# A change to a kernel

A Trainium2 kernel in Tile. Each change is traced through the code before it is run; then its result is given, and at the end why.

## The inputs

From the reference program:

~~~python
D_MODEL = 1024
BATCH = 1
SEQ = 1024
DEPTH = 1
PLE_DIM = 256
EPS = 1e-6
NEG = -1e30
GDN_HEADS = 4
GDN_DK = 128
GDN_DV = 128
GDN_CONV = 4
GDN_CHUNK = 64
NSA_HEADS = 8
NSA_GROUPS = 2
NSA_HPG = NSA_HEADS // NSA_GROUPS
NSA_DK = 64
NSA_DV = 64
CMP_LEN = 32
CMP_STRIDE = 16
CMP_HIDDEN = 256
SEL_BLOCK = 64
SEL_TOPN = 16
SEL_QCHUNK = 64
WINDOW = 512
WIN_QBLOCK = 128
FORCED_SCORE = 1e9
D_FF = 2816
FFN_CONV = 3
IN_SPLITS = (
    GDN_HEADS * GDN_DK,
    GDN_HEADS * GDN_DK,
    GDN_HEADS * GDN_DV,
    GDN_HEADS * GDN_DV,
    GDN_HEADS,
    GDN_HEADS,
    NSA_HEADS * NSA_DK,
    NSA_GROUPS * NSA_DK,
    NSA_GROUPS * NSA_DV,
    NSA_GROUPS * NSA_DK,
    NSA_GROUPS * NSA_DV,
    NSA_GROUPS * NSA_DK,
    NSA_GROUPS * NSA_DV,
    NSA_HEADS * 3,
    2 * D_MODEL,
)
D_IN = sum(IN_SPLITS)
kernel_name = 'hybrid_gdn_nsa_convffn_layer'
~~~

The reference program's inputs, by name, type and shape:

~~~text
x: float32 [1, 1024, 1024]
p: float32 [1, 1, 1024, 256]
norm_mix_pre: float32 [1, 1024]
w_in: float32 [1, 1024, 5408]
conv_qkv: float32 [1, 4, 1536]
a_log: float32 [1, 4]
dt_bias: float32 [1, 4]
gdn_norm: float32 [1, 128]
cmp_pos_k: float32 [1, 32, 64]
cmp_w1_k: float32 [1, 2048, 256]
cmp_w2_k: float32 [1, 256, 64]
cmp_pos_v: float32 [1, 32, 64]
cmp_w1_v: float32 [1, 2048, 256]
cmp_w2_v: float32 [1, 256, 64]
w_a2d: float32 [1, 512, 1024]
w_b2d: float32 [1, 512, 1024]
w_o: float32 [1, 1024, 1024]
norm_mix_post: float32 [1, 1024]
norm_ffn_pre: float32 [1, 1024]
w_up: float32 [1, 1024, 5632]
conv_ffn: float32 [1, 3, 5632]
conv_ffn_b: float32 [1, 5632]
w_down: float32 [1, 2816, 1024]
norm_ffn_post: float32 [1, 1024]
w_ple: float32 [1, 256, 1024]
w_ple_gate: float32 [1, 1024, 1024]
norm_ple_post: float32 [1, 1024]
~~~

## The kernel

This version passes the check below. Parts that the changes do not touch are left out, as marked.

~~~python
from contextlib import ExitStack
import concourse.bass as bass
import concourse.tile as tile
from concourse import mybir
from concourse.masks import make_identity
F32 = mybir.dt.float32
F32R = mybir.dt.float32r
AF = mybir.ActivationFunctionType
ALU = mybir.AluOpType
AX = mybir.AxisListType
PSUM = bass.MemoryType.PSUM
DRAM = bass.MemoryType.DRAM
P = 128
SEQ = 1024
NT = SEQ // P
DM = 1024
KD = DM // P
DIN = 5408
EPS = 1e-6
NEG = -1e30
OFF_QA, OFF_KA, OFF_VA, OFF_Z, OFF_BA = 0, 512, 1024, 1536, 2048
OFF_QB, OFF_KCM, OFF_VCM, OFF_KSL, OFF_VSL, OFF_KWI, OFF_VWI, OFF_GN, OFF_MIX = (
    2056, 2568, 2696, 2824, 2952, 3080, 3208, 3336, 3360)
H = 4
NC = 8
DFF = 2816
NF = DFF // P
NH = 8
NCMP = 64
NWO = 5
def rows_to_all(ap, n, offset=0):
    return bass.AP(tensor=ap.tensor, offset=ap.offset + offset, ap=[[0, P], [1, n]])
class Body:
    def __init__(self, tc, io, out, dbg=None, stop=None):
        self.tc, self.nc, self.io, self.out, self.dbg, self.stop = tc, tc.nc, io, out, dbg or {}, stop
        self.nlo = 0
    def pool(self, es, name, bufs=1, side=None, space=None):
        kw = {}
        if side:
            kw["side"] = side
        if space is not None:
            kw["space"] = space
        return es.enter_context(self.tc.tile_pool(name=name, bufs=bufs, **kw))
    def dump(self, name, ap):
        if name in self.dbg:
            self.nc.sync.dma_start(self.dbg[name], ap)
    def lo_of(self, lo, src, hi, eng):
        eng.tensor_sub(lo, src, hi.bitcast(F32))
    def stream(self, src, row0, kt, col0, ncol, lo_eng=None):
        nc, wp = self.nc, self.wp
        w = src.shape[1]
        raw = wp.tile([P, kt, ncol], F32, name="raw", tag="raw", bufs=2)
        nc.sync.dma_start(raw, bass.AP(tensor=src.tensor, offset=src.offset + row0 * w + col0,
                                       ap=[[w, P], [P * w, kt], [1, ncol]]))
        hi = wp.tile([P, kt, ncol], F32R, name="whi", tag="hi", bufs=2)
        lo = wp.tile([P, kt, ncol], F32R, name="wlo", tag="lo", bufs=2)
        nc.scalar.activation(hi, raw, AF.Copy)
        self.lo_of(lo, raw, hi, lo_eng or nc.gpsimd)
        return hi, lo
    def weights(self, pool, src, row0, kt, col0, ncol, tag, bufs=2, pieces=None, lo_eng=None):
        nc = self.nc
        raw = pool.tile([P, kt, ncol], F32, name=f"raw_{tag}", tag=f"raw_{tag}", bufs=bufs)
        w = src.shape[1]
        for c0, c1, n in (pieces or [(0, col0, ncol)]):
            nc.sync.dma_start(raw[:, :, c0:c0 + n], bass.AP(
                tensor=src.tensor, offset=src.offset + row0 * w + c1, ap=[[w, P], [P * w, kt], [1, n]]))
        hi = pool.tile([P, kt, ncol], F32R, name=f"hi_{tag}", tag=f"hi_{tag}", bufs=bufs)
        lo = pool.tile([P, kt, ncol], F32R, name=f"lo_{tag}", tag=f"lo_{tag}", bufs=bufs)
        nc.scalar.activation(hi, raw, AF.Copy)
        self.lo_of(lo, raw, hi, lo_eng or nc.gpsimd)
        return hi, lo
    def mm3(self, ps, lh, ll, rh, rl, start, stop):
        nc = self.nc
        nc.tensor.matmul(ps, lh, rh, start=start, stop=False)
        nc.tensor.matmul(ps, lh, rl, start=False, stop=False)
        nc.tensor.matmul(ps, ll, rh, start=False, stop=stop)
    def rstd_of(self, ss, n, scale, name):
        nc = self.nc
        r = self.small.tile([P, n], F32, name=f"ra_{name}", tag=f"ra{n}", bufs=3)
        nc.vector.tensor_scalar(r, ss, scale, EPS, ALU.mult, ALU.add)
        o = self.small.tile([P, n], F32, name=f"rb_{name}", tag=f"rb{n}", bufs=3)
        nc.gpsimd.tensor_tensor(o, r, self.mhalf[:, 0:n], ALU.pow)
        return o
    def norm_to_T(self, src_t, wbc, hiT, loT, t, work, psp, name, tag="g"):
        nc = self.nc
        xs = work.tile([P, DM], F32, name=f"xs_{name}", tag="ntxs", bufs=2)
        ss = self.small.tile([P, 1], F32, name=f"ss_{name}", tag="ss", bufs=3)
        nc.scalar.activation(xs, src_t, AF.Square, accum_out=ss)
        r = self.rstd_of(ss, 1, 1.0 / DM, name)
        nc.vector.scalar_tensor_tensor(xs, src_t, r, wbc, ALU.mult, ALU.mult)
        self.to_T(xs, hiT, loT, t, psp, name, tag=tag)
    def to_T(self, xs, hiT, loT, t, psp, name, kt=KD, tag="g"):
        nc = self.nc
        for k0 in range(0, kt, 4):
            n = min(4, kt - k0)
            ps = psp.tile([P, 4, P], F32, name=f"pT_{name}", tag=tag)
            for k in range(n):
                nc.tensor.transpose(ps[:, k], xs[:, (k0 + k) * P:(k0 + k + 1) * P], self.ident)
            h = hiT[:, k0:k0 + n, t * P:(t + 1) * P]
            nc.scalar.activation(h, ps[:, 0:n], AF.Copy)
            nc.vector.tensor_sub(loT[:, k0:k0 + n, t * P:(t + 1) * P], ps[:, 0:n], h.bitcast(F32))
    def proj_fm(self, psp, wh, wl, c, uh, ul, kt=KD, tag="pj"):
        ps = psp.tile([P, SEQ], F32, name="pj", tag=tag)
        for th in range(2):
            s = slice(th * 512, th * 512 + 512)
            for k in range(kt):
                self.mm3(ps[:, s], wh[:, k, c:c + P], wl[:, k, c:c + P], uh[:, k, s], ul[:, k, s],
                         k == 0, k == kt - 1)
        return ps
    def run(self):
        nc = self.nc
        with ExitStack() as es:
            self.setup(es)
            self.mixers(es)
            if self.stop == "b":
                self.wes.close()
                self.xes.close()
                return
            self.ffn(es)
    def setup(self, es):
        nc, io = self.nc, self.io
        self.const = c = self.pool(es, "const")
        self.small = self.pool(es, "small")
        self.dr = self.pool(es, "dr", space=DRAM)
        self.wp = self.pool(es, "w")
        self.ident = c.tile([P, P], F32, name="ident")
        make_identity(nc, self.ident)
        self.mhalf = c.tile([P, 64], F32, name="mhalf")
        nc.vector.memset(self.mhalf, -0.5)
        self.ones = c.tile([P, 1], F32, name="ones")
        nc.vector.memset(self.ones, 1.0)
    def load_rows_T(self, pieces, ps_pool, st, dst, tag="g"):
        nc = self.nc
        n0 = 0
        rows = st.tile([P, P], F32, name="rows", tag="rows", bufs=2)
        for ap, n in pieces:
            nc.scalar.dma_start(rows[n0:n0 + n], bass.AP(tensor=ap.tensor, offset=ap.offset, ap=[[P, n], [1, P]]))
            n0 += n
        ps = ps_pool.tile([P, 4, P], F32, name="prow", tag=tag)
        nc.tensor.transpose(ps[:, 0, 0:n0], rows[0:n0], self.ident[0:n0, 0:n0])
        nc.vector.tensor_copy(dst, ps[:, 0, 0:n0])
    def dram2d(self, name, rows, cols):
        t = self.io[name]
        return bass.AP(tensor=t.tensor, offset=t.offset, ap=[[cols, rows], [1, cols]])
    def mixers(self, es_out):
# ... lines 146 to 149 left out
        self.vv = keep.tile([P, NT, 256], F32, name="vv")
        self.sg = keep.tile([P, NT, 32], F32, name="sg")
        self.sgm = keep.tile([P, NT, 28], F32, name="sgm")
        self.cvw = keep.tile([P, 81], F32, name="cvw")
        ges = ExitStack()
        qkvp = self.pool(ges, "qkv")
        self.qkv = [qkvp.tile([P, H, SEQ], F32, name=f"{n}T") for n in "qkv"]
# ... lines 157 to 163 left out
        uh = up.tile([P, KD, SEQ], F32R, name="uh")
        ul = up.tile([P, KD, SEQ], F32R, name="ul")
        yes = ExitStack()
        cy = self.pool(yes, "cy", side="right")
        gates_d = self.dr.tile([20, P, SEQ], F32, name="gates_d")
        ya_d = self.dr.tile([H, P, SEQ], F32, name="ya_d")
        with ExitStack() as e2:
            sp = self.pool(e2, "ws")
            xw = self.pool(e2, "xw")
            wbc = sp.tile([P, DM], F32, name="wbc")
            for t in range(NT):
                x = xw.tile([P, DM], F32, name="xt", tag="xt", bufs=2)
                nc.sync.dma_start(x, io["x"][0, t * P:(t + 1) * P, :])
                if t == 0:
                    nc.scalar.dma_start(wbc, rows_to_all(io["norm_mix_pre"], DM))
                    wsh, wsl = self.weights(sp, win, 0, KD, 0, 288, "ws", 1, pieces=[
                        (0, OFF_VSL, 128), (128, OFF_VWI, 152), (280, OFF_BA, 8)], lo_eng=nc.vector)
                    self.load_rows_T([(io["conv_qkv"], 48), (io["cmp_pos_k"], 16), (io["cmp_pos_v"], 16),
                                      (io["gdn_norm"], 1)], self.psg, sp, self.cvw)
                self.norm_to_T(x, wbc, uh, ul, t, xw, self.psg, f"u{t}")
                ps = self.psg.tile([P, 512], F32, name="psm", tag="g")
# ... lines 185 to 189 left out
        def run_all(gen):
            for _ in gen:
                pass
        pss = {}
        def norms(i):
            if i % 4 == 0:
                pss[0] = self.psgt("pss")
            sq = cy.tile([P, SEQ], F32, name="sq", tag="y", bufs=2)
            nc.scalar.activation(sq, qkvT[i], AF.Square)
            for c in range(NC):
                j = c * H + i % 4
                nc.tensor.matmul(pss[0][:, 0, j:j + 1], sq[:, c * P:(c + 1) * P], self.ones, start=True, stop=True)
            if i == 7:
                self.gp = self.g1 = self.pool(ges, "gdn")
# ... lines 204 to 207 left out
        def conv(n, i):
            wh, wl = self.stream(win, 0, KD, i * P, P)
            ps = self.proj_fm(psJ[n % 2], wh, wl, 0, uh, ul)
            yield
            y = cy.tile([P, SEQ], F32, name="y", tag="y", bufs=2)
            cwt = lambda j: self.cvw[:, j * 12 + i:j * 12 + i + 1]
            nc.scalar.activation(y, ps, AF.Copy, scale=cwt(3))
            for j in (2, 1, 0):
                d = 3 - j
                nc.vector.scalar_tensor_tensor(y[:, d:], ps[:, 0:SEQ - d], cwt(j), y[:, d:], ALU.mult, ALU.add)
            nc.scalar.activation(qkvT[i], y, AF.Silu)
        order = [4, 5, 6, 7, 0, 1, 2, 3, 8, 9, 10, 11]
        inv = None
        for n, i in enumerate(order):
            cv = conv(n, i)
            next(cv)
            if n and order[n - 1] < 8:
                norms(order[n - 1])
            if order[n - 1] == 7:
# ... lines 227 to 234 left out
        def project(off, evac):
            wh, wl = self.stream(win, 0, KD, off, P)
            for th in range(2):
                s = slice(th * 512, th * 512 + 512)
                ps = psF.tile([P, 512], F32, name="pj", tag="f")
                for k in range(KD):
                    self.mm3(ps, wh[:, k], wl[:, k], uh[:, k, s], ul[:, k, s], k == 0, k == KD - 1)
                    if k == 3:
                        yield
                evac(ps, s)
                yield
        def gate_tile(n):
            def evac(ps, s):
                y = cw.tile([P, 512], F32, name="yz", tag="yz", bufs=2)
                nc.scalar.activation(y, ps, AF.Silu if n < 4 else AF.Copy)
                nc.sync.dma_start(gates_d[n][:, s], y)
            return project(OFF_Z + n * P if n < 4 else OFF_MIX + (n - 4) * P, evac)
        def gates():
            for n in range(4, 20):
                yield from gate_tile(n)
# ... lines 255 to 258 left out
        NG = 8
        self.gdn_prep(0)
        nfill = 0
        for c in range(NC):
            at = self.gdn_scan(c, gates_d, ya_d)
            if c + 1 < NC:
                at = at, self.gdn_prep(c + 1)
            else:
                at = at, at
            while nfill < 4 * NG * (c + 1) // NC:
# ... lines 269 to 274 left out
        self.qb = nsar.tile([P, 4, SEQ], F32, name="qb")
        self.kk = [nsar.tile([P, SEQ], F32, name=f"kk{i}") for i in range(2)]
        self.khc = nsar.tile([P, 2, NCMP], F32R, name="khc")
        self.klc = nsar.tile([P, 2, NCMP], F32R, name="klc")
        self.vsc = nsar.tile([P, 2, P], F32R, name="vsc")
# ... lines 280 to 285 left out
        self.cmr = [cp.tile([P, 2, SEQ // 2], F32, name=f"cm{i}") for i in range(2)]
        def cm_evac(n):
            def evac(ps, s):
                o = s.start // 2
                for g in range(2):
                    for l in range(2):
                        nc.scalar.activation(self.cmr[n][l * 64:l * 64 + 64, g, o:o + 256],
                                             ps[g * 64:g * 64 + 64, l::2], AF.Copy)
            return evac
        def q_tile(i):
            def evac(ps, s):
                for hf in range(2):
                    r = slice(hf * 64, hf * 64 + 64)
                    nc.scalar.activation(self.qb[r, i, s], ps[r], AF.Copy, scale=float(2.0 ** (2 * i + hf + 1) / 8.0))
            return project(OFF_QB + i * P, evac)
        for n, off in enumerate((OFF_KCM, OFF_VCM)):
            run_all(project(off, cm_evac(n)))
        for n, off in enumerate((OFF_KSL, OFF_KWI)):
            run_all(project(off, lambda ps, s: nc.scalar.activation(self.kk[n][:, s], ps, AF.Copy)))
        def first_q():
            for i in range(2):
                yield from q_tile(i)
        fq = first_q()
        for at in self.compress():
# ... lines 310 to 317 left out
        self.psf = self.pool(nes, "psf", 1, space=PSUM)
        pa, pes, aes = [], ExitStack(), ExitStack()
        def a_part():
            ues.close()
            psA = self.pool(pes, "psA", 2, space=PSUM, side="right")
            pa.append(self.pool(pes, "pa", side="right").tile([P, KD, SEQ], F32, name="pa"))
            yah, yal = self.load_ya(aes, ya_d)
            wa = self.dram2d("w_a2d", 512, DM)
            for f in range(KD):
                if f % 2 == 0:
                    wh, wl = self.stream(wa, 0, 4, f * P, 2 * P)
                cs = slice(f % 2 * P, f % 2 * P + P)
                for th in range(2):
                    s = slice(th * 512, th * 512 + 512)
                    ps = psA.tile([P, 512], F32, name="pa_", tag="f")
                    for k in range(4):
                        self.mm3(ps, wh[:, k, cs], wl[:, k, cs], yah[:, k, s], yal[:, k, s], k == 0, k == 3)
                    nc.scalar.activation(pa[0][:, f, s], ps, AF.Copy)
                    yield
        yb = []
        def yb_T(pr, c0):
            ps = self.pst.tile([P, 4, P], F32, name="pyb", tag="t")
            for c in range(c0, c0 + 4):
                nc.tensor.transpose(ps[:, c - c0], self.qb[:, pr, c * P:(c + 1) * P], self.ident)
            cs = slice(c0 * P, c0 * P + 512)
            p2 = ps.rearrange("p a b -> p (a b)")
            nc.scalar.activation(yb[0][:, pr, cs], p2, AF.Copy)
            nc.vector.tensor_sub(yb[1][:, pr, cs], p2, yb[0][:, pr, cs].bitcast(F32))
        def under():
            for i in range(2, 4):
                yield from q_tile(i)
            yield from filler
            yield from a_part()
            aes.close()
            yp = self.pool(pes, "yb", side="right")
            yb.extend(yp.tile([P, 4, SEQ], F32R, name=n) for n in ("ybh", "ybl"))
            for pr, c0 in ((0, 0), (1, 0), (0, 4), (1, 4), (2, 0), (3, 0)):
                yb_T(pr, c0)
                yield 1
        todo = under()
        n_work = 5 * (8 + 4 * (16 - NG) + 16) + 6
        cost = lambda i, br: (i + 2 if br == 1 else min(i + 1, 5)) + 1
        total = 4 * sum(cost(i, br) for i in range(NT) for br in (1, 2))
        items = [(g, i, pr, br) for g in range(2) for i in range(NT) for pr in range(2) for br in (1, 2)]
        done_c = done_w = 0
        prev = None
        for it in items:
            g, i, pr, br = it
            if (g, i, pr) == (1, 0, 0):
                self.nsa_group(1, br)
            if (pr, br) == (0, 1):
                self.nsa_q(g, i)
            at = self.nsa_front(*it)
            if prev:
                self.nsa_back(*prev)
            prev = it
            done_c += cost(i, br)
            while done_w < n_work * done_c // (total * 1.0):
                with tc.issue_after(at):
                    done_w += next(todo, None) or 5
        self.nsa_back(*prev)
        run_all(todo)
        pa = pa[0]
        n2.close()
        for i in range(4):
            self.dump(f"yb{i}", self.qb[:, i])
        ybh, ybl = yb
        gpl = self.pool(pes, "gt", side="right")
        wbd = self.dram2d("w_b2d", 512, DM)
        wb = [self.stream(wbd, 0, 4, 0, 2 * P, lo_eng=nc.vector)]
        def gate(n, f, s):
            gt = gpl.tile([P, 512], F32, name="gt", tag="gt", bufs=6)
            nc.sync.dma_start(gt, gates_d[4 + 8 * n + f][:, s])
            nc.scalar.activation(gt, gt, AF.Sigmoid)
            return gt
        for pr in (2, 3):
            yb_T(pr, 4)
        nes.close()
        mes.close()
        xes = self.xes = ExitStack()
        mxp = self.pool(xes, "mx")
        mxh = self.mxh = mxp.tile([P, KD, SEQ], F32R, name="mxh")
        mxl = self.mxl = mxp.tile([P, KD, SEQ], F32R, name="mxl")
        wes = self.wes = ExitStack()
        self.open_wo(wes)
        pm2 = self.pool(pes, "pm2", 6, space=PSUM, side="right")
        for f0 in range(0, KD, 2):
            if f0:
                wb = [self.stream(wbd, 0, 4, f0 * P, 2 * P, lo_eng=nc.vector)]
            for th, f in ((0, f0), (0, f0 + 1), (1, f0), (1, f0 + 1)):
                cs = slice(f % 2 * P, f % 2 * P + P)
                s = slice(th * 512, th * 512 + 512)
                ga, gb = gate(0, f, s), gate(1, f, s)
                nc.vector.tensor_mul(ga, ga, pa[:, f, s])
                ps = pm2.tile([P, 512], F32, name="pab", tag="ab")
                for k in range(4):
                    self.mm3(ps, wb[0][0][:, k, cs], wb[0][1][:, k, cs], ybh[:, k, s], ybl[:, k, s], k == 0, k == 3)
                nc.vector.tensor_mul(gb, ps, gb)
                nc.vector.tensor_add(ga, ga, gb)
                nc.scalar.activation(mxh[:, f, s], ga, AF.Copy)
                self.lo_of(mxl[:, f, s], ga, mxh[:, f, s], nc.vector if f0 == KD - 2 else nc.gpsimd)
        for f in range(KD):
            self.dump(f"mh{f}", mxh[:, f].bitcast(F32))
        pes.close()
    def load_ya(self, es, ya_d):
        nc = self.nc
        yp = self.pool(es, "ya", side="right")
        yah = yp.tile([P, 4, SEQ], F32R, name="yah")
        yal = yp.tile([P, 4, SEQ], F32R, name="yal")
        for h in range(H):
            for th in range(2):
                s = slice(th * 512, th * 512 + 512)
                yt = yp.tile([P, 512], F32, name="yt", tag="yt", bufs=2)
                nc.sync.dma_start(yt, ya_d[h][:, s])
                nc.scalar.activation(yah[:, h, s], yt, AF.Copy)
                self.lo_of(yal[:, h, s], yt, yah[:, h, s], nc.gpsimd)
        return yah, yal
    def psgt(self, name):
        return self.psg.tile([P, H, P], F32, name=name, tag="g")
    def bc(self, ap, n=P):
        return ap.unsqueeze(2).to_broadcast([P, ap.shape[1], n])
    def gdn_small(self, kss):
        nc, io, gp = self.nc, self.io, self.gp
        n = NC * H
        tmp = gp.tile([P, 4 * P], F32, name="small", tag="o")
        self.ntmp = 0
        def t32(name, w=n):
            self.ntmp += w
            return tmp[:, self.ntmp - w:self.ntmp]
        def k32(name):
            return gp.tile([P, n], F32, name=name)
        al = t32("al", H)
        nc.sync.dma_start(al, rows_to_all(io["a_log"], H))
        db = t32("db", H)
        nc.sync.dma_start(db, rows_to_all(io["dt_bias"], H))
        triu = gp.tile([P, P], F32, name="triu", tag="u")
        nc.gpsimd.memset(triu, 1.0)
        nc.gpsimd.affine_select(out=triu, in_=triu, pattern=[[1, P]], compare_op=ALU.is_ge, fill=0.0, base=0,
                                channel_multiplier=-1)
        v3 = lambda t: t.rearrange("p (c h) -> p c h", h=H)
        hb = lambda t: t.unsqueeze(1).to_broadcast([P, NC, H])
        sgm = self.sgm
        nc.scalar.activation(sgm, self.sg[:, :, 0:28], AF.Exp, scale=-1.0)
        nc.vector.tensor_scalar(sgm, sgm, 1.0, None, ALU.add)
        nc.vector.reciprocal(sgm, sgm)
        beta = k32("beta")
        nc.vector.tensor_copy(v3(beta), sgm[:, :, 24:28])
        a = t32("a")
# ... lines 466 to 488 left out
        ps = self.psgt("pgc")
        nc.tensor.matmul(ps[:, 0, 0:n], triu, g, start=True, stop=True)
        gc = self.gc = k32("gc")
        nc.vector.tensor_copy(gc, ps[:, 0, 0:n])
# ... lines 493 to 495 left out
        self.rows_d = self.dr.tile([2 * n, P], F32, name="rows_d")
# ... lines 497 to 499 left out
        rows = gp.tile([n, 2, P], F32, name="rows", tag="E")
# ... lines 501 to 506 left out
    def rsqrt(self, ss, name):
        nc, n = self.nc, NC * H
        r = self.gp.tile([P, n], F32, name=name + "s")
        nc.vector.tensor_scalar(r, ss, EPS, None, ALU.add)
        o = self.gp.tile([P, n], F32, name=name)
        nc.gpsimd.tensor_tensor(o, r, self.mhalf[:, 0:n], ALU.pow)
        return o
    def row4(self, r, c, tag, bufs):
        t = self.g1.tile([P, H, P], F32, name=f"row{r}", tag=tag, bufs=bufs)
        a = self.rows_d
        self.nc.sync.dma_start(t.rearrange("p h k -> p (h k)"), bass.AP(
            tensor=a.tensor, offset=a.offset + (r * NC * H + c * H) * P, ap=[[0, P], [1, H * P]]))
        return t
    def decay(self, c, gr, causal):
        nc = self.nc
        E = self.g1.tile([P, H, P], F32, name="E", tag="E", bufs=1)
        for h in range(H):
            nc.vector.tensor_scalar(E[:, h], gr[:, h], self.gc[:, c * H + h:c * H + h + 1], 0.0, ALU.subtract,
                                    ALU.min if causal else ALU.max)
        if causal:
            nc.gpsimd.affine_select(out=E, in_=E, pattern=[[0, H], [1, P]], compare_op=ALU.is_ge, fill=NEG, base=0,
                                    channel_multiplier=-1)
        nc.scalar.activation(E, E, AF.Exp, scale=1.0 if causal else -1.0)
        return E
    def chunk(self, i0, c):
        return self.qkv[i0][:, :, c * P:(c + 1) * P]
    def mm4(self, ps, lhs, rhs):
        for h in range(H):
            self.last_mm = self.nc.tensor.matmul(ps[:, h], lhs[:, h], rhs[:, h], start=True, stop=True).ins
        return ps
    def gdn_inverse32(self):
        nc, gp, n, hn = self.nc, self.gp, NC * H, NC * H // 2
        self.ld = self.dr.tile([NC, P, H, P], F32, name="ld")
        self.xd = self.dr.tile([2, n * 4, 32, 32], F32, name="xd")
        self.blk = blk = gp.tile([P, 4, H, P], F32, name="blk")
        Ls, X = [blk[:, 2 * i:2 * i + 2].rearrange("p a h k -> p (a h k)").rearrange("p (i j) -> p i j", j=32)
                 for i in range(2)]
        tmp = gp.tile([P, 256], F32, name="tmp", tag="T1")
        for hf in range(2):
            for c in range(hf * NC // 2, (hf + 1) * NC // 2):
# ... lines 547 to 550 left out
                E = self.decay(c, gr, False)
                pk = self.mm4(self.psgt("pkk"), k, k)
                L = self.g1.tile([P, H, P], F32, name="L", tag="Z", bufs=2)
# ... lines 554 to 566 left out
            X_ = X[pp]
# ... lines 568 to 582 left out
    def gdn_prep(self, c):
        nc, g1 = self.nc, self.g1
        cs = slice(c * H, (c + 1) * H)
        def sb(name, bufs=1, tag=None):
            return g1.tile([P, H, P], F32, name=name, tag=tag or name, bufs=bufs)
# ... lines 588 to 597 left out
        Z = sb("Z", 2)
        nc.scalar.activation(Z, self.mm4(self.psgt("pz1"), L1, DT), AF.Copy)
        at = self.last_mm
        TT = sb("TT")
# ... lines 602 to 604 left out
        kt = g1.tile([P, H], F32, name="kt", tag="kt", bufs=2)
        nc.vector.tensor_sub(kt, gr[:, :, P - 1], self.gc[:, cs])
        nc.scalar.activation(kt, kt, AF.Exp)
        E = self.decay(c, gr, True)
        nc.scalar.activation(gr, gr, AF.Exp)
        gl = g1.tile([P, H], F32, name="gl", tag="gl", bufs=2)
# ... lines 611 to 635 left out
    def gdn_scan(self, c, z_d, ya_d):
# ... lines 637 to 640 left out
        def sb(name, bufs=1, tag=None):
            return g1.tile([P, H, P], F32, name=name, tag=tag or name, bufs=bufs)
        def pst(name):
            return self.psh.tile([P, H, P], F32, name=name, tag="h")
        pu = pst("pu")
        for h in range(H):
            at = nc.tensor.matmul(pu[:, h], T2[:, h], vb[:, h], start=True, stop=c == 0).ins
            if c:
                at = nc.tensor.matmul(pu[:, h], wn[:, h], S[:, h], start=False, stop=True).ins
        u = sb("u")
        nc.scalar.activation(u, pu, AF.Copy)
        if c < NC - 1:
            pS = self.mm4(pst("pS"), ktl, u)
            Sn = sb("S", 2)
            if c:
                for h in range(H):
                    nc.vector.scalar_tensor_tensor(Sn[:, h], S[:, h], gl[:, h:h + 1], pS[:, h], ALU.mult, ALU.add)
            else:
                nc.vector.tensor_copy(Sn, pS)
            self.S = Sn
        po = pst("po")
        for h in range(H):
            if c:
                nc.tensor.matmul(po[:, h], q[:, h], S[:, h], start=True, stop=False)
            nc.tensor.matmul(po[:, h], qk[:, h], u[:, h], start=c == 0, stop=True)
        o = sb("o")
        nc.vector.tensor_mul(o, po, self.bc(self.rq[:, cs]))
        if "oraw" in self.dbg:
            nc.sync.dma_start(self.dbg["oraw"].rearrange("p (h c k) -> p h c k", h=4, c=8)[:, :, c], o)
        oss = g1.tile([P, H], F32, name="oss", tag="oss", bufs=2)
        for h in range(H):
            jk = g1.tile([P, P], mybir.dt.bfloat16, name="jk", tag="jk", bufs=2)
            nc.scalar.activation(jk, o[:, h], AF.Square, accum_out=oss[:, h:h + 1])
        r = self.rstd_of(oss, H, 1.0 / P, f"o{c}")
        nc.vector.tensor_mul(o, o, self.bc(r))
        pt = pst("poT")
# ... lines 677 to 684 left out
    def nsa_setup(self, es):
        nc, io = self.nc, self.io
        npl = es
        iota = lambda t, pat, base: nc.gpsimd.iota(t, pattern=pat, base=base, channel_multiplier=-1,
                                                   allow_small_or_imprecise_dtypes=True)
        def below(t, pat, base):
            nc.gpsimd.affine_select(out=t, in_=t, pattern=[[-s, m] for s, m in pat], compare_op=ALU.is_ge, fill=NEG,
                                    base=-base, channel_multiplier=1)
        D = self.Dsl = npl.tile([P, SEQ], F32, name="Dsl")
        iota(D, [[1, SEQ]], -(SEQ - P))
        below(D, [[1, SEQ]], -(SEQ - P))
        W = self.Dwi = npl.tile([P, 640], F32, name="Dwi")
# ... lines 697 to 700 left out
        C = self.Dcm = npl.tile([P, NT, NCMP], F32, name="Dcm")
        pat = [[-P, NT], [16, NCMP]]
        iota(C, pat, 31)
        below(C, pat, 31)
        nc.vector.memset(C[:, :, NCMP - 1], NEG)
        self.val = npl.tile([P, 1], F32, name="val")
# ... lines 707 to 709 left out
        self.nslope = npl.tile([P, NH], F32, name="nslope")
        for h in range(NH):
            nc.vector.memset(self.nslope[:, h:h + 1], -(2.0 ** -(h + 1)))
    def compress(self):
        nc, io = self.nc, self.io
        npl = self.pool(self.ces, "cmp")
        for n, s in enumerate("kv"):
            w1 = io[f"cmp_w1_{s}"]
            ph = [self.pss.tile([P, 2, NCMP], F32, name="ph", tag="s") for _ in range(2)]
            for m0 in range(0, 16, 2):
                wt = npl.tile([P, 2, 256], F32, name="w1t", tag="w1t", bufs=2)
                nc.sync.dma_start(wt, bass.AP(tensor=w1.tensor, offset=w1.offset + m0 * P * 256,
                                              ap=[[256, P], [P * 256, 2], [1, 256]]))
                for m in (m0, m0 + 1):
                    X = npl.tile([P, 2, 63], F32, name="cx", tag="cx", bufs=2)
# ... lines 725 to 731 left out
            hT = npl.tile([P, 2, 2, NCMP], F32, name="hT", tag="hT", bufs=1)
# ... lines 733 to 735 left out
            w2 = npl.tile([P, 2, 2, 64], F32, name="w2t", tag="w2t", bufs=1)
# ... lines 737 to 740 left out
            pc = self.pst.tile([P, 2, NCMP], F32, name="pc", tag="t")
# ... lines 742 to 746 left out
            else:
                h2 = npl.tile([P, 4, 2, NCMP], F32, name="h2", tag="h2", bufs=1)
# ... lines 749 to 757 left out
    def nsa_group(self, g, br):
        nc, npl = self.nc, self.nsar
        if g == 0 and br == 1:
            self.kst, self.vst = {}, {}
        kst = self.kst[br] = npl.tile([P, 2, SEQ], F32R, name=f"kst{br}", tag=f"kst{br}", bufs=1)
# ... lines 763 to 768 left out
        vst = self.vst[br] = npl.tile([P, NT, P], F32R, name=f"vst{br}", tag=f"vst{br}", bufs=1)
# ... lines 770 to 773 left out
    def nsa_q(self, g, i):
        nc, npl = self.nc, self.np_
        cols = slice(i * P, i * P + P)
        qs = self.qs = npl.tile([P, 2, 2, P], F32R, name="qs", tag="qs", bufs=2)
        qv = self.qb[:, 2 * g:2 * g + 2, cols]
        for o in range(2):
            a, b = slice(o * 64, o * 64 + 64), slice(64 - o * 64, 128 - o * 64)
            nc.scalar.activation(qs[a, :, o], qv[a], AF.Copy)
            self.lo_of(qs[b, :, o], qv[a], qs[a, :, o], nc.gpsimd)
    def span(self, i, br):
        kb0 = 0 if br == 1 else max(0, i - 4)
        return kb0, i + 1 - kb0
    def nsa_front(self, g, i, pr, br):
# ... lines 787 to 789 left out
        if br == 1:
            mx, nm, rs = [npl.tile([P, 3, 2], F32, name=n, tag=n, bufs=3) for n in ("mx", "nm", "rs")]
            Pc = npl.tile([P, 2, NCMP], F32, name="Pc", tag="Pc", bufs=2)
            self.pairs[h0, i] = st = dict(mx=mx, nm=nm, rs=rs, Pc=Pc)
        else:
            st = self.pairs[h0, i]
        mx, nm, rs = st["mx"], st["nm"], st["rs"]
        def softmax(br, Pt, nk, keys, bias):
            for hh in range(2):
                for c0 in range(0, nk, 512):
                    n = min(512, nk - c0)
                    ps = self.pss.tile([P, 512], F32, name="ps", tag="s")
                    kh, kl = keys(c0, n)
                    nc.tensor.matmul(ps[:, 0:n], qs[:, hh], kh, start=True, stop=False)
                    self.last_mm = nc.tensor.matmul(ps[:, 0:n], qs[:, hh], kl, start=False, stop=True).ins
                    m = mx[:, br, hh:hh + 1]
                    nc.vector.tensor_tensor_reduce(out=Pt[:, hh, c0:c0 + n], in0=ps[:, 0:n], in1=bias[:, c0:c0 + n],
                                                   op0=ALU.add, op1=ALU.max, scale=1.0,
                                                   scalar=m if c0 else -3e38, accum_out=m)
            nc.vector.tensor_mul(nm[:, br], mx[:, br], self.nslope[:, h0:h0 + 2])
            for hh in range(2):
# ... lines 811 to 813 left out
        nk = nb * P
        bias = self.Dsl[:, (7 - i) * P:] if br == 1 else self.Dwi[:, 640 - nk:]
        Pt = st[br] = npl.tile([P, 2, SEQ], F32, name="Pt", tag="Pt", bufs=3)
        softmax(br, Pt, nk, lambda c0, n: [self.kst[br][:, j, kb0 * P + c0:kb0 * P + c0 + n] for j in range(2)],
                bias)
        if br == 1:
            softmax(0, st["Pc"], NCMP, lambda c0, n: (self.khc[:, g], self.klc[:, g]), self.Dcm[:, i])
        return self.last_mm
    def nsa_back(self, g, i, pr, br):
# ... lines 823 to 827 left out
        po = self.pso.tile([P, 2, P], F32, name="po", tag="o")
        for b0 in range(0, nb, 2):
            m = min(2, nb - b0)
            pt = self.pst.tile([P, 2, 2, P], F32, name="pt", tag="t")
# ... lines 832 to 834 left out
            Th = npl.tile([P, 2, 2, P], F32R, name="Th", tag="Th", bufs=2)
            Tl = npl.tile([P, 2, 2, P], F32R, name="Tl", tag="Tl", bufs=2)
            nc.scalar.activation(Th[:, 0:m], pt[:, 0:m], AF.Copy)
            nc.vector.tensor_sub(Tl[:, 0:m], pt[:, 0:m], Th[:, 0:m].bitcast(F32))
            for b in range(m):
                vs = self.vst[br][:, kb0 + b0 + b]
                nc.tensor.matmul(po, vs, Th[:, b], start=b0 + b == 0, stop=False)
                nc.tensor.matmul(po, vs, Tl[:, b], start=False, stop=b0 + b == nb - 1)
        if br == 1:
            pf = st["pf"] = self.psf.tile([P, 3, 2, 64], F32, name="pf", tag="f")
            pt = self.pst.tile([P, 2, 2, P], F32, name="ptc", tag="t")
            nc.tensor.transpose(pt[:, 0, 0], st["Pc"].rearrange("p a b -> p (a b)"), self.ident)
            Tc = npl.tile([P, 2, P], F32R, name="Tc", tag="Tc", bufs=1)
# ... lines 848 to 856 left out
        ob = npl.tile([64, 2, P], F32, name="ob", tag="ob", bufs=2)
        nc.scalar.activation(ob, po[64:128], AF.Copy)
        oT = npl.tile([P, P], F32, name="oT", tag="oT", bufs=2)
# ... lines 860 to 864 left out
        sc = npl.tile([P, 3, 2], F32, name="sc", tag="sc", bufs=2)
# ... lines 866 to 870 left out
        tm = npl.tile([P, 3, 2, 64], F32, name="tm", tag="tm", bufs=2)
# ... lines 872 to 875 left out
    def post(self, ps, wbc, res, dst, name, junk=None):
        nc = self.nc
        ss = self.small.tile([P, 1], F32, name=f"ss_{name}", tag="ss", bufs=3)
        nc.scalar.activation(dst if junk is None else junk, ps, AF.Square, accum_out=ss)
        r = self.rstd_of(ss, 1, 1.0 / DM, name)
        nc.vector.scalar_tensor_tensor(dst, ps, r, wbc, ALU.mult, ALU.mult)
        nc.vector.tensor_add(dst, dst, res)
    def resident(self, pool, w, ks):
        nc, a, out = self.nc, self.io[w], []
        for k in ks:
            raw = self.wp.tile([P, DM], F32, name="raw", tag="raw", bufs=2)
            nc.sync.dma_start(raw, bass.AP(tensor=a.tensor, offset=a.offset + k * P * DM, ap=[[DM, P], [1, DM]]))
            hi = pool.tile([P, DM], F32R, name=f"{w}h{k}")
            lo = pool.tile([P, DM], F32R, name=f"{w}l{k}")
            nc.scalar.activation(hi, raw, AF.Copy)
            self.lo_of(lo, raw, hi, (nc.vector, nc.gpsimd)[k % 2])
            out.append((hi, lo))
        return out
    def open_wo(self, es):
        self.wo = self.resident(self.pool(es, "woA"), "w_o", range(NWO))
    def token_mm(self, ps, lh, ll, w, s, half=None):
        n = len(w)
        for k in range(n) if half is None else (range(NWO), range(NWO, n))[half]:
            for hf in range(2):
                c = slice(hf * 512, hf * 512 + 512)
                self.mm3(ps[:, c], lh[:, k, s], ll[:, k, s], w[k][0][:, c], w[k][1][:, c], k == 0, k == n - 1)
    def ffn(self, es_out):
        nc, io = self.nc, self.io
        h1d = self.dr.tile([NT, P, DM], F32, name="h1d")
        hes = ExitStack()
        jes = ExitStack()
        psd = self.pool(hes, "psd", 4, space=PSUM)
        psJ = self.pool(jes, "psJ2", 2, space=PSUM, side="right")
        mxh, mxl = self.mxh, self.mxl
        wp = self.pool(self.wes, "woB")
        self.wo += self.resident(wp, "w_o", range(NWO, KD))
        wpost = wp.tile([P, DM], F32, name="wpost")
        nc.scalar.dma_start(wpost, rows_to_all(io["norm_mix_post"], DM))
        wpre = wp.tile([P, DM], F32, name="wpre")
        nc.scalar.dma_start(wpre, rows_to_all(io["norm_ffn_pre"], DM))
        pw = {}
        def product(t, half):
            if half == 0:
                pw[t] = psJ.tile([P, DM], F32, name="pwo", tag="pj")
            self.token_mm(pw[t], mxh, mxl, self.wo, slice(t * P, t * P + P), half)
        for half in range(2):
            for t in range(2):
                product(t, half)
        for t in range(NT):
            s = slice(t * P, t * P + P)
            x = wp.tile([P, DM], F32, name="x2", tag="x2", bufs=2)
            nc.sync.dma_start(x, io["x"][0, s, :])
            h1 = wp.tile([P, DM], F32, name="h1", tag="h1", bufs=2)
            self.post(pw.pop(t), wpost, x, h1, f"h1{t}")
            nc.sync.dma_start(h1d[t], h1)
            self.dump(f"h1{t}", h1)
            if t + 2 < NT:
                for half in range(2):
                    product(t + 2, half)
            self.norm_to_T(h1, wpre, mxh, mxl, t, wp, psd, f"hn{t}", tag="d")
        self.wes.close()
        self.up_down(hes, jes, mxh, mxl, psJ, psd, h1d)
    def up_down(self, hes, jes, hnh, hnl, psJ, psd, h1d):
        nc, io = self.nc, self.io
        wup, wdn = self.dram2d("w_up", DM, 2 * DFF), self.dram2d("w_down", DFF, DM)
        fp = self.pool(hes, "facc", side="right")
        facc = fp.tile([P, NT, DM], F32, name="facc")
        cv = fp.tile([P, 4, 2 * NF], F32, name="cv")
        ap_ = self.pool(hes, "act", side="right")
        cp = self.pool(jes, "convp")
        for j in range(2):
            pcs = [(io["conv_ffn"][0, 2 * j], 2 * NF), (io["conv_ffn"][0, 1] if j == 0 else io["conv_ffn_b"], 2 * NF)]
            self.load_rows_T(pcs, psd, cp, cv[:, 2 * j:2 * j + 2].rearrange("p a b -> p (a b)"), tag="d")
        def conv(ps, c, tag):
            y = cp.tile([P, SEQ], F32, name=f"y{tag}", tag=f"y{tag}", bufs=2)
            nc.scalar.activation(y, ps, AF.Identity, scale=cv[:, 2, c:c + 1], bias=cv[:, 3, c:c + 1])
            for j in (1, 0):
                d = 2 - j
                nc.vector.scalar_tensor_tensor(y[:, d:], ps[:, 0:SEQ - d], cv[:, j, c:c + 1], y[:, d:], ALU.mult,
                                               ALU.add)
            return y
        def up(f, half):
            wh, wl = self.stream(wup, 0, KD, half * DFF + f * P, P)
            y = conv(self.proj_fm(psJ, wh, wl, 0, hnh, hnl), half * NF + f, "gv"[half])
            if half == 0:
                nc.scalar.activation(y, y, AF.Gelu_apprx_tanh)
            return y
        def gated(f, yg, yv, lo_eng):
            nc.vector.tensor_mul(yv, yg, yv)
            ah = ap_.tile([P, SEQ], F32R, name="ah", tag="ah", bufs=3)
            al = ap_.tile([P, SEQ], F32R, name="al", tag="al", bufs=3)
            nc.scalar.activation(ah, yv, AF.Copy)
            self.lo_of(al, yv, ah, lo_eng)
            raw = self.wp.tile([P, DM], F32, name="raw", tag="raw", bufs=2)
            nc.sync.dma_start(raw, wdn[f * P:(f + 1) * P, :])
            wdh = ap_.tile([P, DM], F32R, name="wdh", tag="wdh", bufs=2)
            wdl = ap_.tile([P, DM], F32R, name="wdl", tag="wdl", bufs=2)
            nc.scalar.activation(wdh, raw, AF.Copy)
            self.lo_of(wdl, raw, wdh, nc.gpsimd)
            return ah, al, wdh, wdl
        def down(prs, first):
            for t in range(NT):
                s = slice(t * P, t * P + P)
                for hf in range(2):
                    c = slice(hf * 512, hf * 512 + 512)
                    ps = psd.tile([P, 512], F32, name="pd", tag="d")
                    for i, (ah, al, wdh, wdl) in enumerate(prs):
                        self.mm3(ps, ah[:, s], al[:, s], wdh[:, c], wdl[:, c], i == 0, i == len(prs) - 1)
                    if first:
                        nc.scalar.activation(facc[:, t, c], ps, AF.Copy)
                    else:
                        nc.vector.tensor_add(facc[:, t, c], facc[:, t, c], ps)
        groups = [(f, f + 1) for f in range(0, NF - 2, 2)] + [(NF - 2,), (NF - 1,)]
        prs, first = [], True
        for grp in groups:
            if grp[0] == NF - 2:
                self.ple_early(hes)
            nxt = []
            for f in grp:
                yg = up(f, 0)
                if f == grp[0] and prs and f < NF - 1:
                    down(prs, first)
                    first = False
                yv = up(f, 1)
                nxt.append(gated(f, yg, yv, nc.vector if f == NF - 1 else nc.gpsimd))
            if f == NF - 1:
                down(prs, False)
            prs = nxt
        jes.close()
        self.xes.close()
        self.ple(hes, prs, down, facc, ap_, psd, h1d)
    def ple_early(self, hes):
        self.ple_es = ExitStack()
        self.pa = self.pool(self.ple_es, "pleA", side="right")
        self.we = self.resident(self.pa, "w_ple", range(2))
    def ple(self, hes, prs, down, facc, ap_, psd, h1d):
        nc, io = self.nc, self.io
        es = ExitStack()
        pp = self.pool(es, "ple")
        psE = self.pool(es, "psE", 4, space=PSUM, side="right")
        down(prs, False)
        wg = self.resident(pp, "w_ple_gate", range(KD))
        wf = pp.tile([P, DM], F32, name="wf")
        nc.scalar.dma_start(wf, rows_to_all(io["norm_ffn_post"], DM))
        wl_ = pp.tile([P, DM], F32, name="wl_")
        nc.scalar.dma_start(wl_, rows_to_all(io["norm_ple_post"], DM))
        a = slice(0, P)
        pes, hs = {}, {}
        def inp(t):
            pa = self.pa
            pt = pa.tile([P, 256], F32, name="pt", tag="pt", bufs=1)
            nc.sync.dma_start(pt, io["p"][0, 0, t * P:t * P + P, :])
            ph = pa.tile([P, 2, P], F32R, name="ph", tag="ph", bufs=1)
            pl = pa.tile([P, 2, P], F32R, name="pl", tag="pl", bufs=1)
            self.to_T(pt, ph, pl, 0, psd, f"p{t}", kt=2, tag="d")
            pe = pes[t] = ap_.tile([P, DM], F32, name="pe", tag="ah", bufs=3)
            for hf in range(2):
                c = slice(hf * 512, hf * 512 + 512)
                ps = psd.tile([P, 512], F32, name="pi", tag="d")
                for k, (wh, wl) in enumerate(self.we):
                    self.mm3(ps, ph[:, k], pl[:, k], wh[:, c], wl[:, c], k == 0, k == 1)
                nc.scalar.activation(pe[:, c], ps, AF.Copy)
        def res(t):
            h1 = self.wp.tile([P, DM], F32, name="h1r", tag="hi", bufs=2)
            nc.sync.dma_start(h1, h1d[t])
            jk = ap_.tile([P, DM], F32, name="jk", tag="wdh", bufs=2)
            self.post(facc[:, t], wf, h1, facc[:, t], f"h2{t}", jk)
        def turn(t):
            hh = ap_.tile([P, KD, P], F32R, name="hh", tag="al", bufs=3)
            hl = ap_.tile([P, KD, P], F32R, name="hl", tag="wdl", bufs=2)
            self.to_T(facc[:, t], hh, hl, 0, psd, f"h{t}", tag="d")
            hs[t] = hh, hl
        def out(t):
            hh, hl = hs.pop(t)
            e = self.wp.tile([P, DM], F32, name="e", tag="lo", bufs=2)
            jk = ap_.tile([P, DM], F32, name="jk", tag="wdh", bufs=2)
            ss = self.small.tile([P, 2], F32, name="sse", tag="sse", bufs=2)
            cs = [slice(hf * 512, hf * 512 + 512) for hf in range(2)]
            for hf, c in enumerate(cs):
                ps = psE.tile([P, 512], F32, name="pg", tag="e")
                for k, (wh, wl) in enumerate(wg):
                    self.mm3(ps, hh[:, k], hl[:, k], wh[:, c], wl[:, c], k == 0, k == KD - 1)
                nc.scalar.activation(e[:, c], ps, AF.Sigmoid)
                nc.vector.tensor_mul(e[:, c], e[:, c], pes[t][:, c])
                nc.scalar.activation(jk[:, c], e[:, c], AF.Square, accum_out=ss[:, hf:hf + 1])
            r0 = self.small.tile([P, 2], F32, name="r0", tag="r0", bufs=2)
            nc.vector.tensor_scalar(r0[:, 0:1], ss[:, 0:1], 1.0 / DM, EPS, ALU.mult, ALU.add)
            nc.vector.scalar_tensor_tensor(r0[:, 0:1], ss[:, 1:2], 1.0 / DM, r0[:, 0:1], ALU.mult, ALU.add)
            nc.gpsimd.tensor_tensor(r0[:, 1:2], r0[:, 0:1], self.mhalf[:, 0:1], ALU.pow)
            for hf, c in enumerate(cs if t == NT - 1 else [slice(0, DM)]):
                nc.vector.scalar_tensor_tensor(e[:, c], e[:, c], r0[:, 1:2], wl_[:, c], ALU.mult, ALU.mult)
                (nc.gpsimd if t == NT - 1 and hf == 0 else nc.vector).tensor_add(e[:, c], e[:, c], facc[:, t, c])
                (nc.scalar, nc.sync)[hf].dma_start(self.out[0, t * P:t * P + P, c], e[:, c])
        inp(0)
        res(0)
        inp(1)
        turn(0)
        res(1)
        for t in range(NT):
            if t + 1 < NT:
                turn(t + 1)
            if t + 2 < NT:
                inp(t + 2)
                res(t + 2)
            out(t)
        es.close()
        self.ple_es.close()
        hes.close()
_INS = ['x', 'p', 'norm_mix_pre', 'w_in', 'conv_qkv', 'a_log', 'dt_bias', 'gdn_norm', 'cmp_pos_k', 'cmp_w1_k',
        'cmp_w2_k', 'cmp_pos_v', 'cmp_w1_v', 'cmp_w2_v', 'w_a2d', 'w_b2d', 'w_o', 'norm_mix_post', 'norm_ffn_pre',
        'w_up', 'conv_ffn', 'conv_ffn_b', 'w_down', 'norm_ffn_post', 'w_ple', 'w_ple_gate', 'norm_ple_post']
def kernel(**inputs):
    import numpy as np
    import concourse.bacc as bacc
    from concourse.bass_utils import run_bass_kernel_spmd
    nc = bacc.Bacc("TRN2", target_bir_lowering=False, num_devices=1)
    arrays, io = {}, {}
    for name in _INS:
        a = np.ascontiguousarray(inputs[name])
        arrays[f"in_{name}"] = a
        io[name] = nc.dram_tensor(f"in_{name}", a.shape, mybir.dt.from_np(a.dtype), kind="ExternalInput").ap()
    out = nc.dram_tensor("out_0", (1, SEQ, DM), F32, kind="ExternalOutput").ap()
    with tile.TileContext(nc, schedule_with_timeline_sim=True) as tc:
        Body(tc, io, out).run()
    r = run_bass_kernel_spmd(nc, [arrays], core_ids=[0])
    return r.results[0]["out_0"]
~~~

## The check

Each version is built for the chip and then run in the instruction-level simulator with its race detector on. The run must end, and the outputs must be finite and agree with the reference within bounds. A version can fail by a data race, a semaphore race, a deadlock, NaN or inf, wrong values, a read of memory that it has not written, or a refusal by the build. The simulator fills memory that was never written with NaN and refuses most reads of bytes that still belong to an earlier tile. Tile gives a tile its slot at its first write; tiles of one tag take their slots in the order in which the code first writes them, while other ready work may be reordered; a deadlock over slots is found when the kernel is built.

## Change 1, to the kernel above

~~~diff
--- before.py
+++ after.py
@@ -403,7 +403,7 @@
         pm2 = self.pool(pes, "pm2", 6, space=PSUM, side="right")
         for f0 in range(0, KD, 2):
             if f0:
-                wb = [self.stream(wbd, 0, 4, f0 * P, 2 * P, lo_eng=nc.vector)]
+                wb = [self.stream(wbd, 0, 4, f0 * P, 2 * P)]
             for th, f in ((0, f0), (0, f0 + 1), (1, f0), (1, f0 + 1)):
                 cs = slice(f % 2 * P, f % 2 * P + P)
                 s = slice(th * 512, th * 512 + 512)
@@ -973,8 +973,8 @@
             nc.scalar.activation(wdh, raw, AF.Copy)
             self.lo_of(wdl, raw, wdh, nc.gpsimd)
             return ah, al, wdh, wdl
-        def down(prs, first):
-            for t in range(NT):
+        def down(prs, first, ts=range(NT)):
+            for t in ts:
                 s = slice(t * P, t * P + P)
                 for hf in range(2):
                     c = slice(hf * 512, hf * 512 + 512)
@@ -985,35 +985,30 @@
                         nc.scalar.activation(facc[:, t, c], ps, AF.Copy)
                     else:
                         nc.vector.tensor_add(facc[:, t, c], facc[:, t, c], ps)
-        groups = [(f, f + 1) for f in range(0, NF - 2, 2)] + [(NF - 2,), (NF - 1,)]
-        prs, first = [], True
-        for grp in groups:
-            if grp[0] == NF - 2:
+        prs = []
+        for f0 in range(0, NF, 2):
+            if f0 == NF - 2:
                 self.ple_early(hes)
             nxt = []
-            for f in grp:
+            for f in (f0, f0 + 1):
                 yg = up(f, 0)
-                if f == grp[0] and prs and f < NF - 1:
-                    down(prs, first)
-                    first = False
+                if f == f0 and prs:
+                    down(prs, f0 == 2)
                 yv = up(f, 1)
                 nxt.append(gated(f, yg, yv, nc.vector if f == NF - 1 else nc.gpsimd))
-            if f == NF - 1:
-                down(prs, False)
             prs = nxt
         jes.close()
         self.xes.close()
-        self.ple(hes, prs, down, facc, ap_, psd, h1d)
+        self.ple(hes, lambda t: down(prs, False, (t,)), facc, ap_, psd, h1d)
     def ple_early(self, hes):
         self.ple_es = ExitStack()
         self.pa = self.pool(self.ple_es, "pleA", side="right")
         self.we = self.resident(self.pa, "w_ple", range(2))
-    def ple(self, hes, prs, down, facc, ap_, psd, h1d):
+    def ple(self, hes, down, facc, ap_, psd, h1d):
         nc, io = self.nc, self.io
         es = ExitStack()
         pp = self.pool(es, "ple")
         psE = self.pool(es, "psE", 4, space=PSUM, side="right")
-        down(prs, False)
         wg = self.resident(pp, "w_ple_gate", range(KD))
         wf = pp.tile([P, DM], F32, name="wf")
         nc.scalar.dma_start(wf, rows_to_all(io["norm_ffn_post"], DM))
@@ -1028,7 +1023,8 @@
             ph = pa.tile([P, 2, P], F32R, name="ph", tag="ph", bufs=1)
             pl = pa.tile([P, 2, P], F32R, name="pl", tag="pl", bufs=1)
             self.to_T(pt, ph, pl, 0, psd, f"p{t}", kt=2, tag="d")
-            pe = pes[t] = ap_.tile([P, DM], F32, name="pe", tag="ah", bufs=3)
+            pe = pes[t] = pa.tile([P, DM], F32, name="pe", tag="pe", bufs=2) if t % 2 else ap_.tile(
+                [P, DM], F32, name="pe", tag="ah", bufs=3)
             for hf in range(2):
                 c = slice(hf * 512, hf * 512 + 512)
                 ps = psd.tile([P, 512], F32, name="pi", tag="d")
@@ -1066,16 +1062,20 @@
                 nc.vector.scalar_tensor_tensor(e[:, c], e[:, c], r0[:, 1:2], wl_[:, c], ALU.mult, ALU.mult)
                 (nc.gpsimd if t == NT - 1 and hf == 0 else nc.vector).tensor_add(e[:, c], e[:, c], facc[:, t, c])
                 (nc.scalar, nc.sync)[hf].dma_start(self.out[0, t * P:t * P + P, c], e[:, c])
-        inp(0)
-        res(0)
-        inp(1)
-        turn(0)
+        for t in range(3):
+            inp(t)
+        for t in range(NT):
+            down(t)
+            if t == 1:
+                res(0)
+                turn(0)
         res(1)
         for t in range(NT):
             if t + 1 < NT:
                 turn(t + 1)
+            if t + 3 < NT:
+                inp(t + 3)
             if t + 2 < NT:
-                inp(t + 2)
                 res(t + 2)
             out(t)
         es.close()
~~~

### Trace

1. The diff, hunk by hunk.
- Mixer tail: `self.stream(wbd, ...)` for f0 > 0 loses `lo_eng=nc.vector`, so the `wlo` subtraction goes to GpSimd (SBUF tiles of pool `w`).
- `down` gains `ts=range(NT)`, selecting which t rows of `facc` are accumulated. It touches `psd` tag `d`.
- Groups become eleven pairs. The singles (20,) and (21,) merge into one pair, so the last `prs` holds two quadruples of `ah`, `al`, `wdh`, `wdl`.
- `ple` receives a one-argument `down`, and the whole-range call at its head goes.
- `inp`: odd t takes `pe` from `pleA` (new tag `pe`, two slots, [P, 1024] F32); even t stays on `ap_` tag `ah`.
- Opening of `ple`: inp(0..2), then down(0..7) with res(0) and turn(0) after down(1). In the loop, `inp(t + 3)` replaces `inp(t + 2)`.

2. Mixer tail. `self.lo_of(lo, raw, hi, lo_eng or nc.gpsimd)` now takes GpSimd with `raw`, `hi.bitcast(F32)` and `lo`, all SBUF tiles. The Trainium skill (PSUM page) bars GpSimd only from PSUM operands, so this is legal. Tags `raw`, `hi`, `lo` and their order do not change, and Tile orders the accesses.

3. The up/down loop. f0 = 0: `prs` is empty, so no `down`; two `gated` calls fill `wdh` slots with f = 0, 1. f0 = 2: `up(2, 0)`, then `down(prs, f0 == 2)` with first=True copies into every `facc` tile, then `gated(2)` takes the freed `wdh` slot. A middle trip, f0 = 10: `down` consumes 8 and 9 and adds to `facc`, then gated(10) and gated(11). The last, f0 = 20: `down` consumes 18 and 19, then gated(20) and gated(21). All pairs up to 19 are consumed, and 20, 21 remain in `prs`. The lambda in `lambda t: down(prs, False, (t,))` reads `prs = nxt`, which is (20, 21). `facc` was initialised at f0 = 2. The sums are complete if all down(t) run.

4. Is there room for `pe` with two slots? The peak is the last trip of the loop, with `convp` and `mx` still open. Bytes per partition: `mxh`, `mxl` 65536; `facc` 32768; `cv` 704; `act` ten tiles of 4096 = 40960; `w` six of 4096 = 24576; `convp` 1024 + 16384 = 17408; `pleA` 16384 for `we`, 3072 for `pt`, `ph`, `pl`, 8192 for `pe` = 27648. These make 209600. `const` (about 800) and `small` (19 padded slots, about 608) bring it to about 211008. The Trainium skill's SBUF page gives about 208 KiB usable, 212992. About 1,800 bytes remain, assuming the partly unseen mixer pools are closed by then. In `ple` proper, `mx` and `convp` (82944) go and `ple` takes 65536 + 8192 = 73728, which is smaller. PSUM: `psd` 4 banks and `psE` 4 banks, with `psJ2` closed; 8 in all.

5. Slots at entry to `ple`. Tag `ah`, three slots: f = 20, 21 live, one free (19 was last read by the down in trip f0 = 20). Tag `al`, three slots: likewise one free. Tag `wdh`, two slots: 20 and 21, none free. Tag `wdl`, two slots: 20 and 21, none free. The four live pairs are read by every down(t), t = 0..7, so their release waits for the matmuls of down(7).

6. inp(0) takes the free `ah` slot for pe0. inp(1) takes a `pleA` slot. inp(2) asks for an `ah` slot: holders are f = 20, 21 and pe0. pe0 is read in out(0), later; f = 20 is released after down(7). So the two `nc.scalar.activation(pe[:, c], ps, AF.Copy)` of inp(2) cannot run until down(7) is through. Does this alone stop everything? Its two `pi` tiles hold two of the four `psd` banks. `pd` tiles of down can cycle through the other two, since slots come from a free pool. Taken alone, the wait is slow but can end.

7. The next placement: after down(1) come `res(0)` and `turn(0)`. res(0) runs
`jk = ap_.tile([P, DM], F32, name="jk", tag="wdh", bufs=2)` and
`self.post(facc[:, t], wf, h1, facc[:, t], ...)`. In `post` the first line is `nc.scalar.activation(dst if junk is None else junk, ps, AF.Square, accum_out=ss)`, the first write of `jk`. It needs a `wdh` slot. Both belong to f = 20 and 21, and the remaining readers are `wdh[:, c]` in down(2)..down(7). So the Square waits for down(7).

8. What hangs on that Square? `ss` feeds `rstd_of`, whose `r` feeds `scalar_tensor_tensor(dst, ps, r, wbc, ...)` writing `facc[:, 0]`, then the add of `res`. `turn(0)` calls `to_T(facc[:, t], hh, hl, 0, psd, f"h{t}", tag="d")`, and `nc.tensor.transpose(ps[:, k], xs[...], self.ident)` reads that `facc[:, 0]`. So the first write of both `pT_h0` tiles, tag `d` of `psd`, waits on the Square.

9. Can down(2) go ahead meanwhile? Its tile is `psd.tile([P, 512], F32, name="pd", tag="d")`, the same tag `d`. Tiles of one tag are first written in code order, and the two `pT_h0` tiles stand in the code before the `pd` tiles of down(2). The matmuls of down(2) therefore wait for the transposes of turn(0). Reordering of other ready work does not help, because these matmuls are themselves the tag's later first writes.

10. The cycle closes: down(2) first write of `pd` → transposes of `pT_h0` → `facc[:, 0]` after `post` → `jk` slot in `wdh` → release of `wdh` 20 or 21 → matmuls of down(2)..down(7). No other event frees a `wdh` slot. `turn(0)` adds a second tie: `hl` in tag `wdl`, two slots, also held by 20 and 21. Its second tile, k0 = 4, is tied to the same `facc[:, 0]`.

11. Does the free `hh` slot or the spare `psd` bank open a way out? `hh` in `al` gets the slot of f = 19, but `hh` is written from the transpose. A spare bank does not let `pd` pass an unwritten earlier tile of its tag. The cycle stands regardless of bank count.

12. Remaining places. In the main loop `inp(t + 3)` gives pe3, 5, 7 in `pleA` two slots: pe1 and pe3 fill them, and pe5 is made at t = 2, after out(1) consumed pe1. On `ah`, pe4 at t = 1 has space once f = 20, 21 are gone. All t from 0 to 7 get an `inp`. No missing write appears there.

13. Weighing. The space total fits narrowly, and the arithmetic of `facc` and `pe` is consistent. The slot cycle of steps 7 to 10 is independent of timing and is met while the schedule is being built, before any value exists. The forecast is a deadlock over slots between the `wdh` tag and the `d` tag, reported by the build.

Verdict before the run: it deadlocks (chance of passing: 4 in 100).

### Result

The version deadlocked.

~~~text
DeadlockException: Deadlock detected!
Tile h1r_15421 (needed by I-15422, InstDMACopy from kernel.py::1036) is waiting for a slot of tag 'hi' of pool 'w' (bufs=2); all of that tag's slots are held by h1r_15245, h1r_15368.
Tile pt_15514 (needed by I-15515, InstDMACopy from kernel.py::1022) is waiting for a slot of tag 'pt' (without tag= or offset=, a tile's tag is its name) of pool 'pleA' (bufs=1); all of that tag's slots are held by pt_15395.
Tile pe_15196 (needed by I-15204, InstActivation from kernel.py::1033) is waiting for a slot of tag 'ah' of pool 'act' (bufs=3); all of that tag's slots are held by ah_14934, ah_15064, pe_15144.
Tile jk_15247 (needed by I-15249, InstActivation from kernel.py::879) is waiting for a slot of tag 'wdh' of pool 'act' (bufs=2); all of that tag's slots are held by wdh_14940, wdh_15070.
If the tiles on a line above must be live at the same time, raise bufs= for their tag or give some of them another tag.
  line 1098, in kernel: with tile.TileContext(nc, schedule_with_timeline_sim=True) as tc:
~~~

## Trying a fix

Steps 6 to 10 hold the fault. The message's jk_15247 is res(0)'s `jk`, refused by wdh_14940 and wdh_15070 (f = 20, 21); pe_15196 is step 6's pe2. Step 10 adds `hl` on `wdl`. Separate slots for both break the cycle and keep the early turn.

~~~diff
--- before.py
+++ after.py
@@ -1035,9 +1035,10 @@
             h1 = self.wp.tile([P, DM], F32, name="h1r", tag="hi", bufs=2)
             nc.sync.dma_start(h1, h1d[t])
-            jk = ap_.tile([P, DM], F32, name="jk", tag="wdh", bufs=2)
+            jk = pp.tile([P, DM], F32, name="jkr", tag="jkr", bufs=1)
             self.post(facc[:, t], wf, h1, facc[:, t], f"h2{t}", jk)
         def turn(t):
             hh = ap_.tile([P, KD, P], F32R, name="hh", tag="al", bufs=3)
-            hl = ap_.tile([P, KD, P], F32R, name="hl", tag="wdl", bufs=2)
+            hl = pp.tile([P, KD, P], F32R, name="hl0", tag="hl0", bufs=1) if t == 0 else ap_.tile(
+                [P, KD, P], F32R, name="hl", tag="wdl", bufs=2)
             self.to_T(facc[:, t], hh, hl, 0, psd, f"h{t}", tag="d")
             hs[t] = hh, hl
~~~

With `jk` and the first `hl` in pool `ple`, and `hh` in the third `al` slot, res(0) and turn(0) need only down(0), so the `pd` tiles of down(2) can follow. The two tiles raise `ple` to 81920 bytes and the total there to about 209984 of about 208 KiB. The remaining risk is pe2, whose two `pi` tiles hold two of four `psd` banks until down(7); the other two should suffice for `pd` and `pT_h0`. Chance of passing: 84 in 100.

The patched version passed the check.

The run confirms that with `jk` and the first `hl` in pool `ple` the build ends and the check passes; it was not run on a chip. The patch cures the fault and keeps `turn(0)` after `down(1)`. It gives up 8192 bytes, and every `res` shares one `jk` slot. Neither of its two slot changes was tested alone. "Steps 6 to 10 hold the fault" is too wide: step 6's pe2 wait remains and passes. "need only down(0)" is false: in tag `d` the `pT_h0` tiles also follow the `pd` tiles of `down(1)`.

## Why change 1 failed

The deciding rule is in the check's text: a tile gets its slot at its first write, and tiles of one tag are first written in code order. Work placed inside the `down` loop therefore must not wait for a slot that the loop's end frees, if the first write of its own `psd` tiles depends on that slot and these tiles stand before later `pd` tiles. Before the change `down(prs, False)` ran whole at the head of `ple`, ahead of every `res` and `turn`.

On a chip. The build stops while the instructions are being ordered, so no program exists and nothing reaches a chip.

The trace in hindsight. Steps 7 to 10 decided it, and they hold. Step 6's judgement that the pe2 wait can end by itself is borne out, since the patched version keeps `inp(2)` ahead of the `down` loop. Step 4 assumed that partly unseen mixer pools were closed; the passing build with the same `pe` slots settles that space doubt. The tag order in step 9 rests on the stated slot rule, as the message does not list tag `d`.

To carry over. When a whole consuming loop is split so that later work is interleaved, check each tile that this work takes from the tags the loop's operands still hold, and whether its own tiles in a shared tag stand before the loop's remaining tiles and either get their first write only once that slot is granted, or hold all of the shared tag's slots until then.
